# A change to a kernel

A Trainium2 kernel in raw Bass. Each change is traced through the code before it is run; then its result is given, and at the end why.

## The inputs

From the reference program:

~~~python
D_MODEL = 1024
BATCH = 1
SEQ = 512
DEPTH = 2
N_MIXERS = 2
N_NSA_LAYERS = (DEPTH + 1) // 2
N_RG_LAYERS = DEPTH // 2
EPS = 1e-6
NSA_HEADS = 16
NSA_GROUPS = 4
NSA_HPG = NSA_HEADS // NSA_GROUPS
HEAD_DIM = 64
CMP_STRIDE = 16
CMP_BLOCK = 2 * CMP_STRIDE
CMP_HIDDEN = 256
SEL_BLOCK = 64
SEL_TOP_N = 8
WINDOW = 512
Q_BLOCK = 128
N_BRANCH = 3
Q_DIM = NSA_HEADS * HEAD_DIM
KV_DIM = NSA_GROUPS * HEAD_DIM
NSA_IN = Q_DIM + 6 * KV_DIM + N_BRANCH * NSA_HEADS
RNN_WIDTH = 1408
RNN_BLOCKS = 16
RNN_BLOCK_W = RNN_WIDTH // RNN_BLOCKS
CONV_WIDTH = 4
RG_C = 8.0
FFN_HIDDEN = ((8 * D_MODEL // 3 + 255) // 256) * 256
N_ATTN_LAYERS = (DEPTH + 1) // 2
N_RWKV_LAYERS = DEPTH // 2
DA_HEADS = 8
DA_HEAD_DIM = D_MODEL // (2 * DA_HEADS)
DA_QBLOCK = 128
RMS_EPS = 1e-5
RW_HEAD = 64
RW_HEADS = D_MODEL // RW_HEAD
RW_DECAY_LORA = max(32, int(round(1.8 * D_MODEL ** 0.5 / 32)) * 32)
RW_AAA_LORA = max(32, int(round(1.8 * D_MODEL ** 0.5 / 32)) * 32)
RW_GN_EPS = 64e-5
def setup_inputs(seed=0):
    out = dict(first_inputs(seed))
    for name, value in second_inputs(seed + 1).items():
        if name != "x":
            out[name + "_2"] = value
    return out
def setup_inputs(seed=0):
    import zlib
    import numpy as np
    out = dict(_drawn_inputs(seed))
    spreads = {}
    factors = {'nsa_cmp_pos': 3.14,
     'nsa_q_gain': 5.862,
     'nsa_k_gain': 5.378,
     'rg_b_a': 8.0,
     'rg_b_x': 8.0,
     'attn_subln_g_2': 6.655,
     'rw_w1_2': 8.0,
     'rw_w2_2': 8.0,
     'rw_a0_2': 5.053,
     'rw_k_k_2': 7.627,
     'rw_k_a_2': 5.778,
     'rw_lnx_g_2': 21.73,
     'rw_lnx_b_2': 25.229,
     'moe_rg_b_2': 4.776,
     'moe_re_b_2': 6.945}
    for name, (base, spread) in spreads.items():
        noise = np.random.default_rng([zlib.crc32(name.encode()), seed]).standard_normal(out[name].shape)
        drawn = base * np.exp(spread * noise) if base else spread * noise
        out[name] = __import__('jax').numpy.asarray(drawn.astype(out[name].dtype))
    for name, factor in factors.items():
        out[name] = (out[name] * factor).astype(out[name].dtype)
    return out
~~~

## The kernel

This version passes the check below. Parts that the changes do not touch are left out, as marked.

~~~python
import math
from contextlib import ExitStack
import concourse.bass as bass
from concourse import mybir
F32 = mybir.dt.float32
F32R = mybir.dt.float32r
BF16 = mybir.dt.bfloat16
I32 = mybir.dt.int32
U32 = mybir.dt.uint32
P = 128
SEQ = 512
D = 1024
KD = D // P
TC = SEQ // P
HD = 64
FFN = 2816
RNN = 1408
RB = 16
RW = RNN // RB
KR = RNN // P
# ... lines 21 to 28 left out
        self.eng, self.sem, self.n, self.base = eng, sem, 0, None
    def link(self, ins):
        self.n += 1
        ins.then_inc(self.sem, 1)
        self.eng.wait_ge(self.sem, self.n if self.base is None else self.base + self.n)
        return ins
    def round(self, it, links):
        self.start, self.links = self.n, links
        self.base = it * links
# ... lines 38 to 41 left out
        self.base = None
# ... lines 43 to 63 left out
    def __init__(self, B, name, st, kt, cols, loads, tile=None):
# ... lines 65 to 70 left out
def dense(B, name, n, tiles, kt, kp, width, loads, x, act_body=None, dve_body=None, unrolled=False, xhi=None, xlo=None, is_split=False, pool_body=None, dve_head=None, norm=None, early=None, sp_tail=None, slots=None):
    nc, ACT, ALU = B.nc, B.ACT, B.ALU
    with ExitStack() as st:
# ... lines 74 to 82 left out
        ps = st.enter_context(nc.psum_tensor(name + "_ps", [P, 2 * tiles, SEQ], F32))
# ... lines 84 to 111 left out
        def _(pe):
            def products(i, slot, r):
# ... lines 114 to 121 left out
                for o, k in order:
                    cols = slice(o * width, (o + 1) * width)
# ... lines 124 to 210 left out
        last = B.nc.tensor.matmul(out[c * 32:(c + 1) * 32, 0:P], B.ones_d[:, 0:32], src[:, c * P:(c + 1) * P], start=(k == 0), stop=(k == KD - 1))
# ... lines 212 to 214 left out
        last = B.nc.tensor.matmul(out[:, c * P:(c + 1) * P], B.ident[:, 32 * c:32 * c + 1].broadcast_to([P, P]), rows, start=True, stop=True)
    return last
class RmsModulate:
    def __init__(self, B, name, st, gain, layer, part, scaled, rstd, summed_early=False):
        nc = B.nc
        self.summed_early = summed_early
        self.B, self.gain, self.layer, self.part, self.t, self.rstd = B, gain, layer, part, scaled, rstd
        self.coef = st.enter_context(nc.sbuf_tensor(name + "_coef", [P, KD], F32))
        self.ps = st.enter_context(nc.psum_tensor(name + "_ps", [P, SEQ], F32))
        self.act_squared, self.dve_squared = B.sem(name + "_act_squared"), B.sem(name + "_dve_squared")
        self.summed, self.rooted, self.coef_ready, self.inverted, self.spreaded, self.scaled = (B.sem(f"{name}_{s}") for s in (
            "summed", "rooted", "coef_ready", "inverted", "spreaded", "scaled"))
# ... lines 227 to 229 left out
        B = self.B
# ... lines 231 to 233 left out
        B = self.B
# ... lines 235 to 237 left out
        B = self.B
# ... lines 239 to 245 left out
    def spread(self, pe):
# ... lines 247 to 249 left out
        B = self.B
# ... lines 251 to 253 left out
        B = self.B
# ... lines 255 to 257 left out
        B, ALU = self.B, self.B.ALU
        B.nc.vector.scalar_tensor_tensor(out=self.coef[:], in0=B.modT[:, self.layer, self.part + 1], scalar=1.0,
                                         in1=B.cols(self.gain, self.layer * KD, KD), op0=ALU.add, op1=ALU.mult).then_inc(self.coef_ready, 1)
# ... lines 261 to 267 left out
        B, ALU = self.B, self.B.ALU
        B.nc.vector.scalar_tensor_tensor(out=self.t[:, k], in0=B.xT[:, k], scalar=self.coef[:, k:k + 1], in1=self.ps[:],
                                         op0=ALU.mult, op1=ALU.mult).then_inc(self.scaled, 1)
    def remainder(self, k, xlo, xhi):
        B, ALU = self.B, self.B.ALU
        return B.nc.vector.scalar_tensor_tensor(out=xlo, in0=self.t[:, k], scalar=B.modT[:, self.layer, self.part, k:k + 1],
                                                in1=xhi.bitcast(F32), op0=ALU.add, op1=ALU.subtract)
def constants(B, norm, early):
    nc, A = B.nc, B.A
    ACT, ALU = B.ACT, B.ALU
    with ExitStack() as st:
        ps = st.enter_context(nc.psum_tensor("c_ps", [P, 7, 512], F32))
        xrow = st.enter_context(nc.sbuf_tensor("c_xrow", [P, TC, D], F32))
        vrow = st.enter_context(nc.sbuf_tensor("c_vrow", [P, NV, P], F32))
        modw = st.enter_context(nc.sbuf_tensor("c_modw", [P, KD, 2 * D], F32))
        modrow = st.enter_context(nc.sbuf_tensor("c_modrow", [P, 512], F32))
        m_loaded = [B.sem(f"c_m_loaded{k}") for k in range(KD)]
        cond_ready, m_summed, m_rowed, m_turned, vec_ready = (B.sem("c_" + s) for s in ("cond_ready", "m_summed", "m_rowed", "m_turned", "vec_ready"))
# ... lines 286 to 288 left out
        B.cmp_mask = st.enter_context(nc.sbuf_tensor("c_cmp_mask", [P, TC, 32], F32))
        B.router_loaded = nc.alloc_semaphore("router_loaded")
        B.y_dram = nc.dram_tensor("expert_rows", (ROOM * BLK, D), F32, kind="Internal").ap()
        pool_chain, turned, taken, masks_zero = B.sem("c_pool_chain"), B.sem("c_turned"), B.sem("c_taken"), B.sem("c_masks_zero")
        block = st.enter_context(nc.Block())
        B.vec = {}
# ... lines 295 to 306 left out
        def _(sp):
# ... lines 308 to 310 left out
            sp.wait_ge(m_loaded[KD - 1], 16)
            early.load(sp)
        @block.vector
        def _(dve):
            nc.vector.memset(vrow[:], 0.0).then_inc(masks_zero, 1)
            nc.vector.memset(B.ones_d[:], 1.0 / D).then_inc(ones_ready, 1)
# ... lines 317 to 323 left out
            for u in range(4):
                dve.wait_ge(turned, u + 1)
                for q in range(2):
                    nc.vector.tensor_copy(B.xT[:, 2 * u + q], ps[:, (2 * u + q) % 4]).then_inc(taken, 1)
            dve.wait_ge(turned, 5)
# ... lines 329 to 331 left out
            dve.wait_ge(m_turned, 1)
            nc.vector.tensor_tensor(B.modT[:, 0, 0:2].rearrange("p a (h j) -> p (a h) j", j=4),
                                    psR.rearrange("p (j t x) -> p t j x", t=4, x=32)[:, :, :, 0],
                                    B.cols("ada_b", 0, 2 * KD).rearrange("p (t j) -> p t j", j=4), ALU.add)
        @block.scalar
        def _(act):
            act.dma_start(xrow[:], A["x"].rearrange("b (c p) d -> p (b c) d", p=P)).then_inc(x_loaded, 16)
            w = A["ada_w"][0].rearrange("(k p) n -> p k n", p=P)
            for k in range(KD):
                if k == 2:
                    act.wait_ge(v_loaded, 16 * len(dmas))
                act.dma_start(modw[:, k], w[:, k, 0:2 * D]).then_inc(m_loaded[k], 16)
            act.wait_ge(vec_ready, 1)
            nc.scalar.activation(B.cond[:], B.cols("c"), ACT.Silu).then_inc(cond_ready, 1)
# ... lines 346 to 348 left out
            act.wait_ge(m_summed, 1)
            nc.scalar.activation(modrow[:], psM, ACT.Copy).then_inc(m_rowed, 1)
        @block.gpsimd
        def _(pool):
            chain = Chain(pool, pool_chain)
            chain.link(nc.gpsimd.memset(B.ident[:], 0.0))
            chain.link(nc.gpsimd.affine_select(out=B.ident[:], in_=B.ident[:], compare_op=ALU.not_equal, fill=1.0,
# ... lines 356 to 363 stand in the diff
                                               base=-31, pattern=[[P, TC], [-16, 32]], channel_multiplier=1))
            nc.gpsimd.tensor_copy(B.ident_b[:], B.ident[:])
            nc.gpsimd.tensor_copy(B.causal_b[:], B.causal[:])
            nc.gpsimd.tensor_copy(B.cmp_mask_b[:], B.cmp_mask[:])
            for h in range(2):
# ... lines 369 to 376 stand in the diff
                                 (B.br[:, layer, 0:GROUPS], A["moe_rg_b_2"][layer:layer + 1, :]),
                                 (B.br[:, layer, GROUPS:], A["moe_re_b_2"][layer:layer + 1, :])):
                    pool.dma_start(dst, src).then_inc(B.router_loaded, 16)
        @block.tensor
        def _(pe):
            pe.wait_ge(x_loaded, 16)
            pe.wait_ge(pool_chain, 2)
            for u in range(4):
                if u >= 2:
                    pe.wait_ge(taken, 2 * (u - 1))
                for q in range(2):
                    k = 2 * u + q
                    for c in range(TC):
                        last = nc.tensor.transpose(ps[:, k % 4, c * P:(c + 1) * P], xrow[:, c, k * P:(k + 1) * P], B.ident[:])
                last.then_inc(turned, 1)
            pe.wait_ge(v_loaded, 16 * len(dmas))
            for tile in range(NV):
                last = nc.tensor.transpose(ps[:, 4 + tile // 4, (tile % 4) * P:(tile % 4 + 1) * P], vrow[:, tile, :], B.ident[:])
            last.then_inc(turned, 1)
            pe.wait_ge(cond_ready, 1)
            pe.wait_ge(ones_ready, 1)
            for k in range(KD):
                pe.wait_ge(m_loaded[k], 16)
# ... lines 400 to 404 left out
            last.then_inc(m_summed, 1)
            norm.spread(pe)
            pe.wait_ge(taken, KD)
            pe.wait_ge(m_rowed, 1)
            for j in range(4):
                last = nc.tensor.transpose(psR[:, j * P:(j + 1) * P], modrow[:, j * P:(j + 1) * P], B.ident[:])
            last.then_inc(m_turned, 1)
def add_mixed(B, layer, part, tiles=2):
# ... lines 413 to 419 left out
def ffn(B, layer):
    nc, A, ACT, ALU = B.nc, B.A, B.ACT, B.ALU
# ... lines 422 to 424 left out
    with ExitStack() as st:
        with ExitStack() as s2:
            normed = s2.enter_context(nc.sbuf_tensor(f"ffn{layer}_normed", [P, KD, SEQ], F32))
# ... lines 428 to 433 left out
        with ExitStack() as s2:
# ... lines 435 to 437 left out
            gated = s2.enter_context(nc.sbuf_tensor(f"ffn{layer}_silu", [P, 2, SEQ], F32))
# ... lines 439 to 458 left out
def nsa(B):
    nc, A, ACT, ALU = B.nc, B.A, B.ACT, B.ALU
# ... lines 461 to 471 left out
    with ExitStack() as st:
# ... lines 473 to 501 left out
        with ExitStack() as s2:
# ... lines 503 to 512 left out
            heads = s2.enter_context(nc.sbuf_tensor("cp_heads", [24, 12, P], F32R))
# ... lines 514 to 526 left out
            psO = s2.enter_context(nc.psum_tensor("cp_psO", [P, SEQ], F32))
# ... lines 528 to 534 left out
            turned, v_taken, squared, summed, rooted, root_inverted, q_scaled, inverted = (B.sem("cp_" + s) for s in (
                "turned", "v_taken", "squared", "summed", "rooted", "root_inverted", "q_scaled", "inverted"))
            gate_hi, gate_lo, gate_sums, gate_done, gated = (B.sem("cp_" + s) for s in ("gate_hi", "gate_lo", "gate_sums", "gate_done", "gated"))
            hidden, activated, w2_doubled, keys_made, keys_squared, keys_summed, keys_rooted, keys_taken, values_made = (B.sem("cp_" + s) for s in (
                "hidden", "activated", "w2_doubled", "keys_made", "keys_squared", "keys_summed", "keys_rooted", "keys_taken", "values_made"))
            spread, scaled, heads_ready, r_hi = (B.sem("cp_" + s) for s in ("spread", "scaled", "heads_ready", "r_hi"))
# ... lines 541 to 546 left out
            def _(pe):
# ... lines 548 to 582 left out
                for u in range(12):
                    pe.wait_ge(squared, u + 1)
                    nc.tensor.matmul(psS[0:24], B.half_in[:, u], sq[:, u % 4], start=(u == 0), stop=(u == 11)).then_inc(summed, 1)
# ... lines 586 to 590 left out
                pe.wait_ge(heads_ready, 1)
# ... lines 592 to 598 left out
                last.then_inc(gated, 1)
# ... lines 600 to 622 left out
            @block.scalar
            def _(act):
                def square(u):
# ... lines 626 to 632 stand in the diff
                    act.wait_ge(turned, v + 1)
                    nc.scalar.activation(vnat[:, :, v], turn[v].rearrange("p (c d) -> p c d", d=P), ACT.Copy).then_inc(v_taken, 1)
                for u in range(4, 12):
                    act.wait_ge(summed, u - 3)
                    square(u)
                act.wait_ge(summed, 12)
                nc.scalar.activation(rstd[:], psS[0:24], ACT.Sqrt, bias=B.eps_rms[0:24, 0:1]).then_inc(rooted, 1)
                act.wait_ge(gate_sums, 1)
                nc.scalar.activation(gT[:], psT[0:48], ACT.Sigmoid).then_inc(gate_done, 1)
                act.wait_ge(q_scaled, 1)
                nc.scalar.activation(rhi[:], rstd[:], ACT.Copy).then_inc(r_hi, 1)
                act.wait_ge(hidden, 1)
                nc.scalar.activation(hid[:], psR[0][:, :, 0:4 * NC], ACT.Silu).then_inc(activated, 1)
                act.wait_ge(gated, 1)
                for a in range(2):
                    for h in range(2):
                        nc.scalar.activation(gates[:, :, 4 * a:4 * a + 4, h], psG[:, :, (2 * a + h) * 12:(2 * a + h + 1) * 12].rearrange("p c (n b) -> p c n b", b=3), ACT.Copy)
# ... lines 650 to 652 left out
                nc.scalar.activation(ksq[:], psN, ACT.Sqrt, bias=B.eps_rms[:, 0:1]).then_inc(keys_rooted, 1)
# ... lines 654 to 659 left out
            def _(dve):
                chain = Chain(dve, chain_sem)
                def build_rows(v):
# ... lines 663 to 669 left out
                    if v == 0:
                        dve.wait_ge(turned, 4)
# ... lines 672 to 675 left out
                def scale(u):
                    t = HEADED[u]
                    dve.wait_ge(spread, u + 1)
# ... lines 679 to 704 left out
                for h in range(2):
                    half = slice(h * HD, (h + 1) * HD)
                    by_group = lambda T: T.rearrange("p (a h c) -> p a h c", a=2, h=2)[:, :, h]
                    last = nc.vector.scalar_tensor_tensor(out=kcz[half, :, h, 0:NC], in0=by_group(psO[half, 0:4 * NC]), scalar=B.cols("k_gain", 0, 1)[half],
# ... lines 709 to 721 left out
        dense(B, "nsa_out", 4, 2, KD, P, P, out_loads, None, dve_body=add_mixed(B, 0, 2), xhi=ohi, xlo=olo, is_split=True, early=early)
def nsa_attention(B, projT, kz, kcz, vnat, vcz, gates, ohi, olo, early):
    nc, A, ACT, ALU = B.nc, B.A, B.ACT, B.ALU
# ... lines 725 to 732 stand in the diff
        prob = sb("prob", [P, 2, 2, SEQ])
        probT = sb("probT", [P, 2, 2, SEQ])
        negm = sb("negm", [P, 2, 2])
        sums = sb("sums", [P, 2, 2])
        inv = sb("inv", [P, 2, 2])
# ... lines 738 to 740 left out
        modw = sb("modw", [P, KD, D])
        modrow = sb("modrow", [P, 256])
        psS = st.enter_context(nc.psum_tensor("na_psS", [P, 2, 2, SEQ], F32))
        psT = st.enter_context(nc.psum_tensor("na_psT", [P, 2, SEQ], F32))
        psO = st.enter_context(nc.psum_tensor("na_psO", [P, SEQ], F32))
        psC = st.enter_context(nc.psum_tensor("na_psC", [P, SEQ], F32))
        scored, maxed, exped, inverted, normed, turned = (B.sem("na_" + s) for s in ("scored", "maxed", "exped", "inverted", "normed", "turned"))
        taken = [B.sem(f"na_taken{h}") for h in range(2)]
        valued, hi_taken, out_taken = (B.sem("na_" + s) for s in ("valued", "hi_taken", "out_taken"))
        c_scored, c_shifted, c_exped, c_weighed, c_normed, c_turned, c_taken, c_valued, chain_sem = (
            B.sem("na_c_" + s) for s in ("scored", "shifted", "exped", "weighed", "normed", "turned", "taken", "valued", "chain"))
        m_loaded, m_summed, m_rowed, m_turned, m_added = (B.sem("na_m_" + s) for s in ("loaded", "summed", "rowed", "turned", "added"))
# ... lines 753 to 756 left out
        def _(sp):
            early.load(sp)
            for r, (layer, part) in enumerate(PARTS):
                if r:
                    sp.wait_ge(m_summed, r)
                sp.dma_start(modw[:], A["ada_w"][layer].rearrange("(k p) n -> p k n", p=P)[:, :, part * D:(part + 1) * D]).then_inc(m_loaded, 16)
        @block.tensor
        def _(pe):
# ... lines 765 to 815 left out
            def modulation_rows(r):
                pe.wait_ge(m_loaded, 16 * (r + 1))
                if r:
                    pe.wait_ge(m_added, r)
                for k in range(KD):
                    for t in range(4):
                        last = nc.tensor.matmul(psC[t * 32:(t + 1) * 32, 0:256], B.cond[:, k:k + 1].broadcast_to([P, 32]), modw[:, k, t * 256:(t + 1) * 256],
                                                start=(k == 0), stop=(k == KD - 1))
                last.then_inc(m_summed, 1)
            def turn_modulation(r):
                pe.wait_ge(m_rowed, r + 1)
                for c in range(2):
                    last = nc.tensor.transpose(psC[:, 256 + c * P:256 + (c + 1) * P], modrow[:, c * P:(c + 1) * P], B.ident[:])
                last.then_inc(m_turned, 1)
# ... lines 830 to 832 left out
            for u in range(U):
# ... lines 834 to 842 left out
                    turn_blocks(it)
                if l == 2:
                    value_blocks(it)
                    if rounds_of[it] > 0:
# ... lines 847 to 856 stand in the diff
            chain = Chain(dve, chain_sem)
            V = nc.vector
            wide = lambda ap: ap.unsqueeze(3).broadcast_to([P, 2, TC, 32])
            def top(v):
# ... lines 861 to 877 left out
            def invert(u):
                dve.wait_ge(exped, 2 * (u + 1))
                V.reciprocal(inv[:, u % 2], sums[:, u % 2]).then_inc(inverted, 1)
            def add_modulation(r):
                layer, part = PARTS[r]
                by_tile = lambda ap: ap.rearrange("p (t c) -> p t c", c=2)
                dve.wait_ge(m_turned, r + 1)
                V.tensor_tensor(by_tile(B.modT[:, layer, part]), turned_c.rearrange("p (c t j) -> p t c j", c=2, t=4)[:, :, :, 0],
                                by_tile(B.cols("ada_b", (layer * 6 + part) * KD, KD)), ALU.add).then_inc(m_added, 1)
# ... lines 887 to 889 left out
            for u in range(U):
# ... lines 891 to 901 left out
                dve.wait_ge(turned, 2 * (u + 1))
# ... lines 903 to 905 left out
                    V.tensor_tensor(olo[:, it - 1], psO[:], ohi[:, it - 1].bitcast(F32), ALU.subtract).then_inc(out_taken, 1)
                if l == 1:
                    dve.wait_ge(c_turned, it + 1)
# ... lines 909 to 916 stand in the diff
        def _(act):
            def exps(v):
                it, i, b = UNITS[v]
                act.wait_ge(maxed, v + 1)
                if v >= 2:
                    act.wait_ge(turned, 2 * (v - 1))
                for h in range(2):
                    nc.scalar.activation(prob[:, v % 2, h, 0:(i + 1) * P], psS[:, v % 2, h, 0:(i + 1) * P], ACT.Exp,
                                         bias=negm[:, v % 2, h:h + 1], accum_out=sums[:, v % 2, h:h + 1]).then_inc(exped, 1)
# ... lines 926 to 928 left out
            def take_rows(r):
                act.wait_ge(m_summed, r + 1)
                nc.scalar.activation(modrow[:], psC[:, 0:256], ACT.Copy).then_inc(m_rowed, 1)
            def take_out(it):
                act.wait_ge(valued, 8 * (it + 1))
                nc.scalar.activation(ohi[:, it], psO[:], ACT.Copy).then_inc(hi_taken, 1)
# ... lines 935 to 937 left out
            for u in range(U):
# ... lines 939 to 942 left out
                act.wait_ge(turned, 2 * u + 1)
                nc.scalar.activation(probT[:, u % 2, 0, 0:(i + 1) * P], psT[:, 0, 0:(i + 1) * P], ACT.Copy).then_inc(taken[0], 1)
                if l == 0 and it:
                    take_out(it - 1)
                if u + 2 < U:
                    if l == 6:
                        exps_of_blocks(it + 1)
# ... lines 950 to 957 stand in the diff
            for u in range(U):
                it, i, b = UNITS[u]
                pool.wait_ge(inverted, u + 1)
                for h in range(2):
                    part = prob[:, u % 2, h, 0:(i + 1) * P]
                    last = nc.gpsimd.tensor_scalar(part, part, inv[:, u % 2, h:h + 1], gates[:, i, it, h, 1 + b:2 + b], ALU.mult, ALU.mult)
                last.then_inc(normed, 1)
                if u % 8 == 0:
                    pool.wait_ge(c_weighed, it + 1)
                    nc.gpsimd.tensor_tensor(pc[:], pc[:], cs[:, 3].unsqueeze(3).broadcast_to([P, 2, TC, 32]), ALU.mult).then_inc(c_normed, 1)
def rg_lru(B):
    nc, A, ACT, ALU = B.nc, B.A, B.ACT, B.ALU
# ... lines 970 to 972 left out
    GROUP = 3
    with ExitStack() as st:
        yhi = st.enter_context(nc.sbuf_tensor("rg_yhi", [P, KR, SEQ], F32R))
        ylo = st.enter_context(nc.sbuf_tensor("rg_ylo", [P, KR, SEQ], F32R))
# ... lines 977 to 981 left out
        conv = scope.enter_context(nc.sbuf_tensor("rg_conv", [P, KR, SEQ], F32))
        inner = scope.enter_context(nc.sbuf_tensor("rg_inner", [P, 2, SEQ], F32))
# ... lines 984 to 986 left out
        band = scope.enter_context(nc.sbuf_tensor("rg_band", [P, 2, (3 * KR - 2) * P], F32))
# ... lines 988 to 999 left out
        tanhed, gelued, convolved, conv_chain, cubed, band_zeroed, band_loaded = (
            B.sem("rg_" + s) for s in ("tanhed", "gelued", "convolved", "conv_chain", "cubed", "band_zeroed", "band_loaded"))
# ... lines 1002 to 1004 left out
        def gelu_product(dve, i):
            dve.wait_ge(tanhed, i + 1)
            nc.vector.scalar_tensor_tensor(out=gT[:, i], in0=inner[:, i % 2], scalar=1.0, in1=gT[:, i], op0=ALU.add, op1=ALU.mult).then_inc(gelued, 1)
        def take(i, slot, ps):
# ... lines 1009 to 1012 left out
            if i >= 2:
                act.wait_ge(gelued, i - 1)
# ... lines 1015 to 1020 left out
        def convolve(dve, i, slot, ps):
            def link(k, ins):
                ins.then_inc(conv_chain, 1)
                dve.wait_ge(conv_chain, i * 4 + (k + 2))
# ... lines 1025 to 1030 left out
            nc.vector.scalar_tensor_tensor(out=conv[:, i], in0=tap(3), scalar=B.cols("rg_conv_w", i + 3 * KR, 1), in1=conv[:, i], op0=ALU.mult, op1=ALU.add).then_inc(convolved, 1)
            link(3, nc.vector.tensor_scalar(inner[:, slot], inner[:, slot], 0.044715, 1.0, ALU.mult, ALU.add))
            nc.vector.tensor_tensor(inner[:, slot], inner[:, slot], gT[:, i], ALU.mult).then_inc(cubed, 1)
        def load_band(pool):
            nc.gpsimd.memset(band[:], 0.0).then_inc(band_zeroed, 1)
            pool.wait_ge(band_zeroed, 1)
            for g, name in enumerate(("rg_w_a", "rg_w_x")):
                for n, t, at, end in pieces:
                    c = band_at(t, t) + n * RW - t * P
                    pool.dma_start(band[at - t * P:end - t * P, g, c:c + RW], A[name][0, n, at - n * RW:end - n * RW, :]).then_inc(band_loaded, 16)
# ... lines 1041 to 1043 left out
        dense(B, "rg_in", KR, 2, KD, P, P,
              lambda w, i: [(w[:, :, 0:P], w_in[:, :, i * P:(i + 1) * P]),
                            (w[:, :, P:2 * P], w_in[:, :, i * P + RNN:(i + 1) * P + RNN])],
              None, act_body=take, dve_body=convolve, xhi=xhi, xlo=xlo, unrolled=True, norm=RmsModulate(B, "n1_1", x_scope, "norm1_g", 1, 0, gT[:, 0:KD], conv[:, KR - 1]), pool_body=load_band, dve_head=pad, slots=(came[:].rearrange("p (k n) -> p k n", k=KD), in_second[:]))
        x_scope.close()
        with ExitStack() as s2:
            sb = lambda name, shape: s2.enter_context(nc.sbuf_tensor("rga_" + name, shape, F32))
            a = sb("a", [P, 2 * GROUP, SEQ])
            th = sb("th", [P, 2 * GROUP, SEQ])
# ... lines 1053 to 1059 stand in the diff
                "products", "decayed", "squared", "widened", "rooted", "scanned", "y_ready", "y_split"))
            groups = [range(0, 3), range(3, 6), range(6, 9), range(9, KR)]
            block = s2.enter_context(nc.Block())
            SL = 2 * GROUP
# ... lines 1064 to 1080 stand in the diff
                act.wait_ge(lam_ready, 1)
                nc.scalar.activation(t[:, 2], t[:, 1], ACT.Exp, scale=-1.0).then_inc(lam_exp, 1)
                act.wait_ge(decay_ready, 1)
                def finish(group):
                    for j in group:
                        nc.scalar.activation(a[:, j % SL], a[:, j % SL], ACT.Exp, scale=decay[:, 1, j:j + 1]).then_inc(decayed, 1)
                    for j in group:
                        act.wait_ge(widened, j + 1)
                        nc.scalar.activation(th[:, j % SL], th[:, j % SL], ACT.Sqrt).then_inc(rooted, 1)
                def split(group):
                    for j in group:
                        act.wait_ge(y_ready, j + 1)
                        nc.scalar.activation(yhi[:, j], conv[:, j], ACT.Copy).then_inc(y_split, 1)
                for m, group in enumerate(groups):
                    for j in group:
# ... lines 1096 to 1112 stand in the diff
                for group in groups:
                    for j in group:
                        pool.wait_ge(gated, 2 * j + 2)
                        pool.wait_ge(multiplied, min(2 * (j + 2), 2 * KR))
                        nc.gpsimd.tensor_tensor(conv[:, j], ig[:, j % GROUP], conv[:, j], ALU.mult).then_inc(products, 1)
                    for j in group:
# ... lines 1119 to 1121 left out
                        nc.gpsimd.tensor_tensor(q[:, j % 2], a[:, j % SL], a[:, j % SL], ALU.mult).then_inc(squared, 1)
            @block.vector
            def _(dve):
                chain = Chain(dve, chain_sem)
                lam = B.cols("rg_lam")
                chain.link(nc.vector.tensor_scalar(t[:, 0], lam, -1.0, None, ALU.mult))
                nc.vector.tensor_tensor(t[:, 1], t[:, 0], lam, ALU.max).then_inc(lam_ready, 1)
                gelu_product(dve, KR - 1)
# ... lines 1130 to 1141 left out
                def split(group):
                    for j in group:
                        dve.wait_ge(y_split, j + 1)
                        nc.vector.tensor_tensor(ylo[:, j], conv[:, j], yhi[:, j].bitcast(F32), ALU.subtract)
                for m, group in enumerate(groups):
                    if m:
                        split(groups[m - 1])
                    for j in group:
                        dve.wait_ge(squared, j + 1)
                        nc.vector.scalar_tensor_tensor(out=th[:, j % SL], in0=q[:, j % 2], scalar=1.0, in1=th[:, j % SL], op0=ALU.add, op1=ALU.mult).then_inc(widened, 1)
                    for j in group:
                        dve.wait_ge(rooted, j + 1)
                        dve.wait_ge(products, j + 1)
                        chain.link(nc.vector.tensor_tensor(conv[:, j], conv[:, j], th[:, j % SL], ALU.mult))
                        nc.vector.tensor_tensor_scan(conv[:, j], a[:, j % SL], conv[:, j], 0.0, ALU.mult, ALU.add).then_inc(scanned, 1)
                        dve.wait_ge(scanned, j + 1)
# ... lines 1158 to 1163 stand in the diff
ALPHA = (2 * 2) ** 0.25
def add_deepnorm(B):
    nc, ALU = B.nc, B.ALU
# ... lines 1167 to 1170 left out
class LayerNorm:
    def __init__(self, B, name, gain, bias, layer, sq, rows, sums, squares):
        self.B, self.gain, self.bias, self.layer = B, gain, bias, layer
        self.sq, self.mean, self.rstd, self.sums, self.squares = sq, rows[:, 0:P], rows[:, P:2 * P], sums, squares
        self.summed, self.mean_taken, self.averaged, self.centred, self.squared, self.varied = (B.sem(f"{name}_{s}") for s in (
            "summed", "mean_taken", "averaged", "centred", "squared", "varied"))
        self.rooted, self.inverted, self.spreaded, self.scaled, self.normed = (B.sem(f"{name}_{s}") for s in (
            "rooted", "inverted", "spreaded", "scaled", "normed"))
    def sum(self, pe):
        B = self.B
        for k in range(KD):
            last = sum_by_chunk(B, self.sums, B.xT[:, k], k)
        last.then_inc(self.summed, 1)
# ... lines 1184 to 1189 left out
    def spread(self, pe):
        pe.wait_ge(self.inverted, 1)
        spread_chunks(self.B, self.squares, self.rstd).then_inc(self.spreaded, 1)
    def square(self, act):
        B, nc, ACT = self.B, self.B.nc, self.B.ACT
        act.wait_ge(self.summed, 1)
        nc.scalar.activation(self.mean, self.sums[:, 0:P], ACT.Copy).then_inc(self.mean_taken, 1)
# ... lines 1197 to 1199 left out
    def root(self, act):
        B, nc, ACT = self.B, self.B.nc, self.B.ACT
        act.wait_ge(self.varied, 1)
        nc.scalar.activation(self.rstd, self.squares[:, 0:P], ACT.Sqrt, bias=B.eps_ln[:, 0:1]).then_inc(self.rooted, 1)
    def affine(self, act):
        B, nc, ACT = self.B, self.B.nc, self.B.ACT
        for k in range(KD):
            act.wait_ge(self.scaled, k + 1)
            nc.scalar.activation(B.xT[:, k], B.xT[:, k], ACT.Identity, bias=B.cols(self.bias, self.layer * KD + k, 1),
                                 scale=B.cols(self.gain, self.layer * KD + k, 1)).then_inc(self.normed, 1)
    def centre(self, dve):
        B, nc, ALU = self.B, self.B.nc, self.B.ALU
# ... lines 1212 to 1218 left out
        B, nc, ALU = self.B, self.B.nc, self.B.ALU
# ... lines 1220 to 1223 left out
def diff_attention(B):
    nc, A, ACT, ALU = B.nc, B.A, B.ACT, B.ALU
# ... lines 1226 to 1229 left out
    N = KD * TC
    LAST = TC - 1
    with ExitStack() as st:
# ... lines 1233 to 1236 left out
        with ExitStack() as s2:
# ... lines 1238 to 1249 left out
            psO = s2.enter_context(nc.psum_tensor("da_psO", [P, TC, P], F32))
            psV = s2.enter_context(nc.psum_tensor("da_psV", [P, TC, P], F32))
            scored, maxed, exped, combined, turned, taken, valued, o_taken, squared, v_turned, v_taken = (B.sem("da_" + x) for x in (
                "scored", "maxed", "exped", "combined", "turned", "taken", "valued", "o_taken", "squared", "v_turned", "v_taken"))
            summed, varied, rooted, scaled, o_turned, hi_taken, lo_taken, lam_prod, lam_summed, lam_exp, chain_sem = (B.sem("da_" + x) for x in (
# ... lines 1255 to 1336 left out
            def _(act):
                def exps(v):
# ... lines 1339 to 1341 left out
                    for c in range(2):
                        nc.scalar.activation(prob[:, v % 2, c, 0:keys(v)], psS[:, v % 2, c, 0:keys(v)], ACT.Exp,
                                             bias=negm[:, v % 2, c:c + 1], accum_out=sums[:, c, v:v + 1]).then_inc(exped, 1)
# ... lines 1345 to 1462 left out
BLK = 32
MAXB = EXPERTS + 2 * SEQ // BLK
ROOM = MAXB + 4
UNITS = 10
PARTS = 3
def norm_moe(B, layer, gain, bias):
    nc, A, ACT, ALU = B.nc, B.A, B.ACT, B.ALU
    N = f"moe{layer}_"
# ... lines 1471 to 1473 left out
    KH = HID // P
    with ExitStack() as st:
        sb = lambda s, name, shape, dt=F32: s.enter_context(nc.sbuf_tensor(N + name, shape, dt))
# ... lines 1477 to 1480 left out
        with ExitStack() as s2:
# ... lines 1482 to 1488 left out
            before = sb(s2, "before", [P, P])
# ... lines 1490 to 1511 left out
            gated, h = (scratch[:, c:c + P].rearrange("p (a n) -> p a n", a=2) for c in (KD * BLK + P, KD * BLK + 2 * P))
# ... lines 1513 to 1515 left out
            ps = s2.enter_context(nc.psum_tensor(N + "ps", [P, 8, 512], F32))
# ... lines 1517 to 1521 left out
            summed, mean_taken, averaged, centred, squared, varied, rooted, inverted, spreaded = (B.sem(N + s) for s in (
# ... lines 1523 to 1567 left out
            def _(pool):
# ... lines 1569 to 1572 left out
                chain.link(nc.gpsimd.affine_select(out=before[:], in_=before[:], compare_op=ALU.is_ge, fill=1.0, base=0,
                                                   pattern=[[-1, P]], channel_multiplier=1))
# ... lines 1575 to 1592 left out
            def _(pe):
# ... lines 1594 to 1637 left out
                def expert_block(b, e):
                    pe.wait_ge(x_ready, b + 2)
                    for a in range(2):
                        for k in range(KD):
                            cols = ring[:, (PARTS * e + k // KH) % UNITS, k % KH].rearrange("p (g a m j i) -> p a j g m i", g=2, a=2, m=2, j=4)[:, a]
# ... lines 1643 to 1812 left out
        with ExitStack() as s2:
# ... lines 1814 to 1816 left out
            weighed, summed, turned = (B.sem(N + "c_" + s) for s in ("weighed", "summed", "turned"))
# ... lines 1818 to 1843 left out
def combine_and_store(B, N, y_dram, dest, gate):
    nc, ACT, ALU = B.nc, B.ACT, B.ALU
    with ExitStack() as st:
        sb = lambda name, shape: st.enter_context(nc.sbuf_tensor(N + "e_" + name, shape, F32))
        yg, xr, sq, done = sb("yg", [P, 2, TC, D]), sb("xr", [P, TC, D]), sb("sq", [P, D]), sb("done", [P, TC, D])
        gain, bias = sb("gain", [P, D]), sb("bias", [P, D])
        total, less, spare, root, rstd, shift = (sb(x, [P, TC]) for x in ("total", "less", "spare", "root", "rstd", "shift"))
        ps = st.enter_context(nc.psum_tensor(N + "e_ps", [P, 8, 512], F32))
        got = [[B.sem(f"{N}e_got{k}{c}") for c in range(TC)] for k in range(2)]
        rows_loaded, turned, x_taken, joined, summed, centre_ready, squared, rooted, inverted, normed, gained, finished, stored = (
# ... lines 1854 to 1933 left out
def rwkv_operands(B, AR, K, Bt, Vn, bonus, scale, l_dram, xt_dram, x_dram):
    nc, A, ACT, ALU = B.nc, B.A, B.ACT, B.ALU
    At, R, S = AR[:, 0], AR[:, 1], AR[:, 1]
# ... lines 1937 to 1942 left out
    with ExitStack() as st:
        sb = lambda s, name, shape, dt=F32: s.enter_context(nc.sbuf_tensor("ro_" + name, shape, dt))
# ... lines 1945 to 1964 left out
        inv = sb(st, "inv", [16, SEQ])
        ps = st.enter_context(nc.psum_tensor("ro_ps", [P, 8, SEQ], F32))
        proj, psO, psB, psV = ps[:, 0:2], ps[:, 2:4], ps[:, 2:4], ps[:, 6:8].rearrange("p q (c d) -> p q c d", d=HD)
# ... lines 1968 to 1975 left out
        keyed, k_taken, squared, summed, rooted, inverted, spread = (B.sem("ro_" + x) for x in (
# ... lines 1977 to 2023 left out
        def _(pe):
# ... lines 2025 to 2027 left out
            def inner(q):
# ... lines 2029 to 2040 left out
            def sum_squares(u):
                pe.wait_ge(squared, u + 1)
                nc.tensor.matmul(psN, B.half_in[:, u, 0:16], sq[:, u % 2], start=(u == 0), stop=(u == KD - 1)).then_inc(summed, 1)
            def spread_norm(u):
                pe.wait_ge(inverted, 1)
                if u >= 2:
# ... lines 2047 to 2053 stand in the diff
                    last = nc.tensor.matmul(psK[:, u, :, c], rk[:, u % 2, c * P:(c + 1) * P], B.head_mean[:, 0::HD], start=True, stop=True)
                last.then_inc(bonus_summed, 1)
            def turn_values(u):
                pe.wait_ge(v_copied, u + 1)
                if u >= 2:
                    pe.wait_ge(v_taken, u - 1)
                for c in range(NCH):
                    for h in range(2):
                        half = slice(h * HD, (h + 1) * HD)
                        last = nc.tensor.matmul(psV[half, u % 2, c], V[:, u % 2, c * CH:(c + 1) * CH], B.ident[:, half], start=True, stop=True)
# ... lines 2064 to 2333 left out
    nc, A, ACT, ALU = B.nc, B.A, B.ACT, B.ALU
    w_o = A["rw_w_o_2"][0].rearrange("(k p) n -> p k n", p=P)
    with ExitStack() as st:
        sb = lambda s, name, shape, dt=F32: s.enter_context(nc.sbuf_tensor("rw_" + name, shape, dt))
# ... lines 2338 to 2340 left out
        Bt = sb(st, "B", [P, KD, SEQ])
# ... lines 2342 to 2364 left out
def rwkv_result(B, AR, K, Vn, bonus, mixed_g, g_w1, ohi, olo, early):
    nc, A, ACT, ALU = B.nc, B.A, B.ACT, B.ALU
# ... lines 2367 to 2370 left out
    with ExitStack() as st:
        sb = lambda name, shape: st.enter_context(nc.sbuf_tensor("rwy_" + name, shape, F32))
# ... lines 2373 to 2375 left out
        ps = st.enter_context(nc.psum_tensor("rwy_ps", [P, 4, SEQ], F32))
        psO = st.enter_context(nc.psum_tensor("rwy_psO", [P, 2, SEQ], F32))
        psH = st.enter_context(nc.psum_tensor("rwy_psH", [RP, 2, SEQ], F32))
        sem = lambda name: B.sem("rwy_" + name)
        w2_loaded, gain_loaded, hidden, activated, produced, gate_taken = sem("w2_loaded"), sem("gain_loaded"), sem("hidden"), sem("activated"), sem("produced"), sem("gate_taken")
        summed, centred, squared, varied, rooted, chain_sem = sem("summed"), sem("centred"), sem("squared"), sem("varied"), sem("rooted"), sem("chain")
        valued, gained, scaled, added, turned, gated, hi_done = sem("valued"), sem("gained"), sem("scaled"), sem("added"), sem("turned"), sem("gated"), sem("hi_done")
# ... lines 2383 to 2565 left out
def wkv(B, AR, K, Bt, Vn, scale, l_dram, xt_dram, x_dram, bonus, mixed_g, tmp, g_w1):
    nc, ACT, ALU = B.nc, B.ACT, B.ALU
    A, R = 0, 1
    PQ, N = 4, 2 * NCH
# ... lines 2570 to 2574 left out
    with ExitStack() as st:
        sb = lambda name, shape: st.enter_context(nc.sbuf_tensor("wkv_" + name, shape, F32))
# ... lines 2577 to 2586 left out
        ps = st.enter_context(nc.psum_tensor("wkv_ps", [P, 8, SEQ], F32))
        sem = lambda name: B.sem("wkv_" + name)
# ... lines 2589 to 2592 left out
        prod_done, turned, masked, bk_taken = sem("prod_done"), sem("turned"), sem("masked"), sem("bk_taken")
# ... lines 2594 to 2815 left out
def build(nc, A, out):
    B = Build()
    B.nc, B.A, B.out = nc, A, out
    B.ACT, B.ALU = mybir.ActivationFunctionType, mybir.AluOpType
    held = []
    def sem(name):
        held.append(nc.alloc_semaphore(name))
        return held[-1]
    B.sem = sem
# ... lines 2825 to 2828 left out
    B.recycle = recycle
# ... lines 2830 to 2844 left out
    B.upper_copies = ("nsa_q_gain", "nsa_k_gain")
    B.vector_rows = [t0, t1, t2, t3, [flat("ada_b")]]
    def cols(name, start=0, n=None):
        name = {"q_gain": "nsa_q_gain", "k_gain": "nsa_k_gain"}.get(name, name)
        tile, at, count = B.vec[name]
        n = count if n is None else n
        return B.vecT[:, tile * P + at + start:tile * P + at + start + n]
    B.cols = cols
    B.gate_col = lambda layer, part, k: B.modT[:, layer, part, bass.ds(k, 1)]
    with ExitStack() as st:
        def sb(name, shape, dt=F32):
            return st.enter_context(nc.sbuf_tensor(name, shape, dt))
        B.xT = sb("xT", [P, KD, SEQ])
        B.ident = sb("ident", [P, P])
        B.ones_d = sb("ones_d", [P, P])
        B.ones_p = sb("ones_p", [P, P])
        B.ones = sb("ones", [P, P])
        B.head_mean = sb("head_mean", [P, P])
        B.causal = sb("causal", [P, P])
        B.ident_b = sb("ident_b", [P, P], BF16)
# ... lines 2865 to 2871 stand in the diff
        B.wr = sb("wr", [P, 2, KD, GROUPS + EXPERTS])
        B.br = sb("br", [1, 2, GROUPS + EXPERTS])
        B.eps_rms = sb("eps_rms", [P, 1])
        B.eps_ln = sb("eps_ln", [P, 1])
        B.eps_gn = sb("eps_gn", [P, 1])
# ... lines 2877 to 2885 left out
_INS = ["x", "c", "ada_w", "ada_b", "norm1_g", "norm2_g", "nsa_w_in", "nsa_w_out", "nsa_cmp_pos", "nsa_cmp_w1",
        "nsa_cmp_w2", "nsa_q_gain", "nsa_k_gain", "rg_w_in", "rg_conv_w", "rg_conv_b", "rg_w_a", "rg_b_a", "rg_w_x",
        "rg_b_x", "rg_lam", "rg_w_out", "ffn_w_in", "ffn_w_out", "ln1_g_2", "ln1_b_2", "ln2_g_2", "ln2_b_2",
# ... lines 2889 to 2898 left out
    arrays, A = {}, {}
# ... lines 2900 to 2902 left out
        A[name] = nc.dram_tensor(f"in_{name}", a.shape, _mybir.dt.from_np(a.dtype), kind="ExternalInput").ap()
# ... lines 2904 to 2907 left out
~~~

## The check

Each version is built for the chip and then run in the instruction-level simulator with its race detector on. The run must end, and the outputs must be finite and agree with the reference within bounds. A version can fail by a data race, a semaphore race, a deadlock, NaN or inf, wrong values, a read of memory that it has not written, or a refusal by the build. The simulator fills memory that was never written with NaN and refuses most reads of bytes that still belong to an earlier tile. The race detector takes semaphore waits and drains, with what follows from them, as order. Queue order serves between TensorE's matmuls and transposes, except in the row-tile case below; on another engine it does not order a compute instruction's write after an earlier compute instruction's read, whatever the distance. It also counts as data races, when nothing orders them, two engines on one PSUM bank and 32-partition quadrant, reads included; two matmuls from different row tiles of one tiling mode into one bank and quadrant; and two Pool instructions in which different Q7 cores both read or both write the same 16 partitions, the cores being counted from each operand's start partition. A wait on an engine's compute instruction covers its earlier compute instructions. Most reads of SBUF or PSUM bytes last written under another tensor's name are refused, padding included.

## Change 1, to the kernel above

~~~diff
--- before.py
+++ after.py
@@ -356,8 +356,7 @@
                                                base=0, pattern=[[-1, P]], channel_multiplier=1))
             nc.gpsimd.memset(B.causal[:], 0.0)
             nc.gpsimd.memset(B.cmp_mask[:], 0.0)
-            nc.gpsimd.memset(B.half_in[:], 0.0)
-            chain.link(nc.gpsimd.memset(B.half_out[:], 0.0))
+            chain.link(nc.gpsimd.memset(B.half_in[:], 0.0))
             chain.link(nc.gpsimd.affine_select(out=B.causal[:], in_=B.causal[:], compare_op=ALU.is_ge, fill=NEG,
                                                base=0, pattern=[[-1, P]], channel_multiplier=1))
             chain.link(nc.gpsimd.affine_select(out=B.cmp_mask[:], in_=B.cmp_mask[:], compare_op=ALU.is_ge, fill=NEG,
@@ -369,8 +368,6 @@
                 chain.link(nc.gpsimd.affine_select(out=B.half_in[64 * h:64 * h + 64], in_=B.half_in[64 * h:64 * h + 64],
                                         compare_op=ALU.not_equal, fill=1.0 / HD, base=h,
                                         pattern=[[2, 12], [-1, 24]], channel_multiplier=0))
-            chain.link(nc.gpsimd.affine_select(out=B.half_out[:], in_=B.half_out[:], compare_op=ALU.not_equal, fill=1.0,
-                                               base=0, pattern=[[-2, 12], [-1, 2], [0, 64]], channel_multiplier=1))
             for layer in range(2):
                 for dst, src in ((B.wr[:, layer, :, 0:GROUPS], A["moe_rg_w_2"][layer].rearrange("(k p) n -> p k n", p=P)),
                                  (B.wr[:, layer, :, GROUPS:], A["moe_re_w_2"][layer].rearrange("(k p) n -> p k n", p=P)),
@@ -626,7 +623,7 @@
                     nc.scalar.activation(sq[:, u % 4], projT[:, HEADED[u]], ACT.Square).then_inc(squared, 1)
                 act.wait_ge(small_loaded, 48)
                 nc.scalar.activation(whi_g[:], wg[:], ACT.Copy).then_inc(gate_hi, 1)
-                nc.scalar.activation(heads[:], B.half_out[:].rearrange("r u h d -> r u (h d)"), ACT.Copy).then_inc(heads_ready, 1)
+                nc.scalar.activation(heads[:].rearrange("r u (h d) -> r u h d", h=2), B.half_out, ACT.Copy).then_inc(heads_ready, 1)
                 for u in range(4):
                     square(u)
                 for v in range(4):
@@ -725,8 +722,8 @@
     X = mybir.AxisListType.X
     UNITS = [(it, i, b) for it in range(8) for i in range(TC) for b in range(2)]
     U = len(UNITS)
-    PARTS = [(0, p) for p in range(2, 6)] + [(1, p) for p in range(6)]
-    rounds_of = [0, 2, 2, 2, 1, 1, 1, 1]
+    PARTS = [(0, p) for p in range(2, 6)] + [(1, p) for p in range(2)]
+    rounds_of = [0, 1, 1, 1, 1, 1, 1, 0]
     first_round = [sum(rounds_of[:it]) for it in range(8)]
     with ExitStack() as st:
         sb = lambda name, shape, dt=F32: st.enter_context(nc.sbuf_tensor("na_" + name, shape, dt))
@@ -847,10 +844,6 @@
                         modulation_rows(first_round[it])
                 if l == 3 and rounds_of[it] > 0:
                     turn_modulation(first_round[it])
-                if l == 4 and rounds_of[it] > 1:
-                    modulation_rows(first_round[it] + 1)
-                if l == 5 and rounds_of[it] > 1:
-                    turn_modulation(first_round[it] + 1)
             value(U - 1)
         @block.vector
         def _(dve):
@@ -909,8 +902,6 @@
                     V.tensor_copy(pcT[:].rearrange("p h q -> p (h q)"), turned_c).then_inc(c_taken, 1)
                 if l == 3 and rounds_of[it] > 0:
                     add_modulation(first_round[it])
-                if l == 5 and rounds_of[it] > 1:
-                    add_modulation(first_round[it] + 1)
             dve.wait_ge(hi_taken, 8)
             V.tensor_tensor(olo[:, 7], psO[:], ohi[:, 7].bitcast(F32), ALU.subtract).then_inc(out_taken, 1)
         @block.scalar
@@ -950,8 +941,6 @@
                     exps(u + 2)
                 if l == 2 and rounds_of[it] > 0:
                     take_rows(first_round[it])
-                if l == 4 and rounds_of[it] > 1:
-                    take_rows(first_round[it] + 1)
             take_out(7)
         @block.gpsimd
         def _(pool):
@@ -1053,7 +1042,13 @@
             ig = sb("ig", [P, GROUP, SEQ])
             q = sb("q", [P, 2, SEQ])
             t = sb("t", [P, 6, KR])
-            ps = s2.enter_context(nc.psum_tensor("rga_ps", [P, 8, SEQ], F32))
+            modw = sb("modw", [P, 2, 2 * D])
+            ps = s2.enter_context(nc.psum_tensor("rga_ps", [P, 6, SEQ], F32))
+            ps_m = s2.enter_context(nc.psum_tensor("rga_psM", [P, 2, SEQ], F32))
+            m_loaded = [B.sem(f"rga_m_loaded{s}") for s in range(2)]
+            m_summed, m_rowed, m_turned = (B.sem("rga_m_" + s) for s in ("summed", "rowed", "turned"))
+            modrow = inner
+            ada_w = A["ada_w"][1].rearrange("(k p) n -> p k n", p=P)
             chain_sem, multiplied, gated, tanhed_a, lam_ready, lam_exp, decay_ready = (
                 B.sem("rga_" + s) for s in ("chain", "multiplied", "gated", "tanhed", "lam_ready", "lam_exp", "decay_ready"))
             products, decayed, squared, widened, rooted, scanned, y_ready, y_split = (B.sem("rga_" + s) for s in (
@@ -1064,17 +1059,41 @@
             @block.sync
             def _(sp):
                 early.load(sp)
+                for m in range(2 * KD):
+                    if m >= 2:
+                        sp.wait_ge(m_summed, m - 1)
+                    sp.dma_start(modw[:, m % 2], ada_w[:, m // 2, (1 + m % 2) * 2 * D:(2 + m % 2) * 2 * D]).then_inc(m_loaded[m % 2], 16)
             @block.tensor
             def _(pe):
+                def modulation_rows(m):
+                    k, h = m // 2, m % 2
+                    pe.wait_ge(m_loaded[h], 16 * (k + 1))
+                    for t in range(4):
+                        last = nc.tensor.matmul(ps_m[t * 32:(t + 1) * 32, h], B.cond[:, k:k + 1].broadcast_to([P, 32]), modw[:, h, t * 512:(t + 1) * 512],
+                                                start=(k == 0), stop=(k == KD - 1))
+                    last.then_inc(m_summed, 1)
+                def turn_modulation():
+                    pe.wait_ge(m_rowed, 1)
+                    pe.wait_ge(gated, 2 * KR)
+                    for h in range(2):
+                        for j in range(4):
+                            last = nc.tensor.transpose(ps[:, h, j * P:(j + 1) * P], modrow[:, h, j * P:(j + 1) * P], B.ident[:])
+                    last.then_inc(m_turned, 1)
                 for j in range(KR):
-                    if j >= 4:
-                        pe.wait_ge(gated, 2 * (j - 3))
+                    if j >= 3:
+                        pe.wait_ge(gated, 2 * (j - 2))
                     near = [u for u in (j - 1, j, j + 1) if 0 <= u < KR]
                     for g in range(2):
                         for u in near:
                             at = band_at(u, j)
-                            last = nc.tensor.matmul(ps[:, 2 * (j % 4) + g], band[:, g, at:at + P], conv[:, u], start=(u == near[0]), stop=(u == near[-1]))
+                            last = nc.tensor.matmul(ps[:, 2 * (j % 3) + g], band[:, g, at:at + P], conv[:, u], start=(u == near[0]), stop=(u == near[-1]))
                         last.then_inc(multiplied, 1)
+                    if 3 <= j < KR - 1:
+                        modulation_rows(2 * (j - 3))
+                        modulation_rows(2 * (j - 3) + 1)
+                for m in range(2 * (KR - 4), 2 * KD):
+                    modulation_rows(m)
+                turn_modulation()
             @block.scalar
             def _(act):
                 gelu_tanh(act, KR - 1)
@@ -1096,17 +1115,20 @@
                         if j >= SL:
                             act.wait_ge(scanned, j - SL + 1)
                         act.wait_ge(multiplied, 2 * j + 1)
-                        nc.scalar.activation(a[:, j % SL], ps[:, 2 * (j % 4)], ACT.Sigmoid, bias=B.cols("rg_b_a", j, 1)).then_inc(gated, 1)
+                        nc.scalar.activation(a[:, j % SL], ps[:, 2 * (j % 3)], ACT.Sigmoid, bias=B.cols("rg_b_a", j, 1)).then_inc(gated, 1)
                         act.wait_ge(multiplied, 2 * j + 2)
                         if j >= GROUP:
                             act.wait_ge(products, j - GROUP + 1)
-                        nc.scalar.activation(ig[:, j % GROUP], ps[:, 2 * (j % 4) + 1], ACT.Sigmoid, bias=B.cols("rg_b_x", j, 1)).then_inc(gated, 1)
+                        nc.scalar.activation(ig[:, j % GROUP], ps[:, 2 * (j % 3) + 1], ACT.Sigmoid, bias=B.cols("rg_b_x", j, 1)).then_inc(gated, 1)
                         act.wait_ge(gated, 2 * j + 1)
                         nc.scalar.activation(th[:, j % SL], a[:, j % SL], ACT.Tanh, scale=decay[:, 0, j:j + 1]).then_inc(tanhed_a, 1)
                     act.wait_ge(tanhed_a, group[-1] + 1)
                     if m:
                         split(groups[m - 1])
                     finish(group)
+                act.wait_ge(tanhed, KR)
+                act.wait_ge(gelued, KR)
+                nc.scalar.activation(modrow[:], ps_m[:], ACT.Copy).then_inc(m_rowed, 1)
                 split(groups[-1])
             @block.gpsimd
             def _(pool):
@@ -1158,6 +1180,11 @@
                         nc.vector.scalar_tensor_tensor(out=conv[:, j], in0=conv[:, j], scalar=0.5, in1=gT[:, j], op0=ALU.mult, op1=ALU.mult).then_inc(y_ready, 1)
                 dve.wait_ge(y_ready, KR)
                 split(groups[-1])
+                dve.wait_ge(m_turned, 1)
+                for h in range(2):
+                    nc.vector.tensor_tensor(B.modT[:, 1, 2 + 2 * h:4 + 2 * h].rearrange("p a (h j) -> p (a h) j", j=4),
+                                            ps[:, h].rearrange("p (j t x) -> p t j x", t=4, x=32)[:, :, :, 0],
+                                            B.cols("ada_b", (8 + 2 * h) * KD, 2 * KD).rearrange("p (t j) -> p t j", j=4), ALU.add)
         scope.close()
         dense(B, "rg_out", KD, 1, KR, P, P,
               out_loads, None, dve_body=add_mixed(B, 1, 2, tiles=1), xhi=yhi, xlo=ylo, is_split=True, early=early)
@@ -2047,7 +2074,9 @@
                     pe.wait_ge(finished, u - 1)
                 else:
                     pe.wait_ge(out_taken, 2 * KD)
-                nc.tensor.matmul(psB[:, u % 2], B.half_out[0:16, u].rearrange("r h d -> r (h d)"), inv[:], start=True, stop=True).then_inc(spread, 1)
+                for h in range(2):
+                    last = nc.tensor.matmul(psB[h * HD:(h + 1) * HD, u % 2], B.ident[0:16, 2 * u + h:2 * u + h + 1].broadcast_to([16, HD]), inv[:], start=True, stop=True)
+                last.then_inc(spread, 1)
             def sum_bonus(u):
                 pe.wait_ge(bonused, u + 1)
                 for c in range(TC):
@@ -2865,7 +2894,7 @@
         B.causal_b = sb("causal_b", [P, P], BF16)
         B.cmp_mask_b = sb("cmp_mask_b", [P, TC, 32], BF16)
         B.half_in = sb("half_in", [P, 12, 24])
-        B.half_out = sb("half_out", [24, 12, 2, 64])
+        B.half_out = B.ident[0:24, 0:24].rearrange("r (u h) -> r u h", h=2).unsqueeze(3).broadcast_to([24, 12, 2, HD])
         B.vecT = sb("vecT", [P, NV * P])
         B.cond = sb("cond", [P, KD])
         B.modT = sb("modT", [P, 2, 6, KD])
~~~

### Trace

1. Hunks, in order.
 - `constants` (Pool): the `B.half_out` memset goes, and the `B.half_in` memset takes its `chain.link`.
 - `constants`: the `half_out` affine_select goes, one `pool_chain` link fewer.
 - `nsa`: `heads` is copied from the new `B.half_out` view through a 4-D pattern.
 - `nsa_attention`: `PARTS` shrinks from 10 to 6 rounds, `rounds_of` changes, and the second rounds (PE, Vector, Scalar) go.
 - `rg_lru` allocation: `modw` [P, 2, 2D]; `rga_ps` drops to 6 banks; `rga_psM` has 2; two `m_loaded`, plus `m_summed`, `m_rowed`, `m_turned`; `modrow = inner`.
 - `rg_lru` SP: 16 loads. PE: slots `j % 3`, 16 `modulation_rows`, one turn.
 - `rg_lru` Scalar: `j % 3`, and a copy of `ps_m` to `modrow`. Vector: two adds into `B.modT[:, 1, 2:6]`.
 - `rwkv_operands`: the `half_out` matmul becomes two half-height matmuls from `B.ident`.
 - `build`: `half_out` becomes a view of `ident`.

2. Pool chain in `constants`. Are the unlinked memsets still covered? The wait behind `chain.link(nc.gpsimd.memset(B.half_in[:], 0.0))` covers the earlier `causal` and `cmp_mask` memsets, since a wait on an engine's compute instruction covers its earlier compute instructions. The link count before this point is unchanged. PE's `pe.wait_ge(pool_chain, 2)` concerns the two `ident` links, which stay. The removed affine_select was the last link, with only router DMAs behind it. Closed.

3. The `half_out` view. The old fill put 1.0 where r - 2u - h = 0. The view reads `ident[r, 2u + h]`, which is 1.0 exactly there. `ident[0:24, 0:24]` split as (u h) with h=2 gives [24, 12, 2], then a step-0 dim of 64. The output `heads` splits P = 128 into (2, 64). Partition plus three free dims fits a 4-D pattern, and a repeated source element is harmless. `ident` is written in `constants`, under its own name. Closed.

4. `rwkv_operands`. For h=0 and 1 the output is `psB[0:64]` and `psB[64:128]`, K=16, M=64. The result is `inv[2u + h]` on each half, and for u=7, h=1 the column is 15, inside 0:16. Could the second start clear the first result? The halves are quadrants 0-1 and 2-3, so by the Trainium skill's PSUM page the zero region of one does not touch the other. Both have their rows starting at partition 0, so they are not different row tiles. `spread` is incremented on the second, once per u as before. Closed.

5. `nsa_attention`. `rounds_of = [0, 1, 1, 1, 1, 1, 1, 0]` sums to 6 = len(`PARTS`), and `first_round` = [0, 0, 1, 2, 3, 4, 5, 6]. At it=1, r=0: SP has loaded without a wait, PE sums at l=2, Scalar takes rows at l=2, PE turns at l=3, Vector adds at l=3. At it=4, r=3: PE waits `m_added` 3, given at it=3, l=3. At it=6, r=5: `m_loaded` 96, the sixth load. it=7 has none. The removed second rounds lose their producers and waits together on all three engines. Each `modrow` rewrite follows `m_summed` r+1, behind PE's wait for `m_added` r, behind `m_turned` r. The parts made are (0, 2..5), (1, 0) and (1, 1). The `rg_in` norm uses layer 1 part 0 and the following scale part 1, so they are ready. Other `psC` waits are in lines left out.

6. Space in `rg_lru`. `modw` adds 2*2048*4 = 16384 B per partition, and `half_out` returned 12*2*64*4 = 6144 B, so growth is 10240 B. Lines 977 to 986 are partly left out, so no total can be formed. PSUM stays at 6 + 2 = 8 banks.

7. SP and PE loading. m=0 and 1 go out at once. For m=2, `sp.wait_ge(m_summed, 1)` means m=0 has been consumed, the same slot. For m=15 the wait is 14, so m=13 is done. Each `m_loaded[h]` has one DMA in flight, and PE waits 16*(k+1). PE runs m=0,1 after j=3, m=6,7 after j=6, m=12,13 after j=9, then m=14,15 in the tail, `range(14, 16)`. The columns are (1+h)*2D to (2+h)*2D, parts 2-3 and 4-5. The bits are cleared at k=0 only, per bank h and quadrant t, one group in each. The loads do not wait on PE beyond consumed slots, so no cycle shows here. Closed.

8. The three-slot ring. For j=3, PE waits `gated` 2, j=0 done. For j=10 it waits 16, j=7 done, and 7 % 3 = 10 % 3 = 1. Scalar reads banks 2*(j % 3) and +1. The turn at the end writes banks 0 and 1, last used by j=9, and waits `gated` 22. Closed.

9. Scalar's copy of `ps_m`. Is the last accumulation ordered before the read?
 - Write: `modulation_rows(14)` and `(15)` into `ps_m`, banks h=0 and 1, all four quadrants, with `last.then_inc(m_summed, 1)`.
 - Read: `nc.scalar.activation(modrow[:], ps_m[:], ACT.Copy).then_inc(m_rowed, 1)`.
 - Waits directly before: `act.wait_ge(tanhed, KR)` and `act.wait_ge(gelued, KR)`. Both concern the gelu tail and `inner`. Neither comes from PE.
 - `m_summed` is new in this diff. Its only waiter is SP, `sp.wait_ge(m_summed, m - 1)`, whose largest value is 14. Left-out lines are unchanged and cannot name it.

10. Could another wait carry the order? Scalar's latest wait on PE is `act.wait_ge(multiplied, 2 * j + 2)` with j=10, value 22. That increment sits on the j=10 matmuls. Those follow m=13 in the PE queue, so the wait covers m=0..13. But m=14 and 15 are issued after them. `finish` waits `widened`, fed by Vector from `squared`, fed by Pool. Pool waits `gated` and `multiplied` capped at `2 * KR` = 22. Through all of these the knowledge of PE stops at the j=10 products. PE's first later signal Scalar could depend on is `m_turned`, which itself waits `m_rowed`. So the copy is unordered with eight k=7 matmuls on both banks. By the Trainium skill's PSUM page, a TensorE write and a ScalarE read on one bank and quadrant together is also a collision. The finding is a data race, present on every schedule, because the missing edge does not depend on timing.

11. Remaining places. `modrow = inner`: the gelu tail is the last user of `inner` in the printed lines, and `gelued` 11 covers its Vector read. The turn gives `ps[c, h, j*128 + t*32 + x]` = column t*512 + j*128 + c, and the Vector view (t, j) matches tile 4t + j. `ada_b` starts at 8*KD and 10*KD, layer 1 parts 2 and 4. Vector waits `m_turned` 1. These close. If the copy ran early, parts 2 to 5 would lack the k=7 term and be wrong too, but that depends on timing.

12. Weighing. The rewritten views, the ring of three and the layout all hold. Space is unknown but shows no fault. The missing order between the m=14,15 matmuls and the Scalar read of `rga_psM` is certain and precedes any comparison of values. The forecast is a data race.

Verdict before the run: it fails with a data race (chance of passing: 4 in 100).

### Result

The version failed with a data race.

~~~text
PsumBankConflict: PSUM bank conflict (core 0): Activation READ(rga_psM) and the earlier PE WRITE(rga_psM) both use PSUM bank 6, partitions 0-31, and nothing orders them: the earlier instruction is PE instruction #4581 and engine Activation is only synchronized with PE instructions through #4580.
Prior Instruction I-6961 :  PE Matmult wait:S[rga_m_loaded0]>=128 out=[dt.float32@rga_psM_set:[[1024, 32], [1, 512]]] in=[dt.float32@rga_modw_set:[[4096, 128], [1, 512]], dt.float32@cond_set+7:[[8, 128], [0, 32]]] start_tensor_calc=False stop_tensor_calc=True tile_size=(128, 32) tile_position=(0, 0) 
Current Instruction I-7123 : ACT Activation wait:S[rg_gelued]>=11 out=[dt.float32@rg_inner_set:[[1024, 128], [1, 1024]]] in=[dt.float32@rga_psM_set:[[1024, 128], [1, 1024]], 0, 1, 0] func=ActivationFunctionType.Copy  update:S[rga_m_rowed]++1
~~~

## Trying a fix

Steps 9 and 10 found this fault. PE instruction #4581, waiting for `rga_m_loaded0` at 128, is the first matmul of `modulation_rows(14)`; Activation is synchronized only through #4580, the last j=10 product. The copy of `ps_m` needs a wait for `m_summed` at `2 * KD`.

~~~diff
--- before.py
+++ after.py
@@ -1129,4 +1129,5 @@
                 act.wait_ge(tanhed, KR)
                 act.wait_ge(gelued, KR)
+                act.wait_ge(m_summed, 2 * KD)
                 nc.scalar.activation(modrow[:], ps_m[:], ACT.Copy).then_inc(m_rowed, 1)
                 split(groups[-1])
~~~

`m_summed` is raised once per call of `modulation_rows`, 16 in all, so the wait covers both banks in every quadrant. PE reaches the sixteenth without needing `m_rowed`, so no cycle arises. SP's largest wait is 14, and its loads need only consumed slots. What remains is a second fault hidden by the first: an order of `inner` or of the turn's banks 0 and 1 that rests on left-out lines. The printed waits cover these. Chance of passing: 88 in 100.

The patched version passed the check.

The run confirms that the wait for `m_summed` at 16 supplies the missing order and that the printed waits hold in the simulator; the patched version was not run on a chip. The patch cures the fault. It gives up the overlap of the copy with the tail matmuls, which was unsafe. `split(groups[-1])`, queued behind the copy, now starts after them too, though it does not read their banks. The try's sentence "The printed waits cover these" went too far: waits in left-out lines could not be checked; the passing run settled them in the simulator. The printed code shows no other place to mend.

## Why change 1 failed

The rule is that two engines on one PSUM bank and 32-partition quadrant need an order between them. It comes from the stated check and the Trainium skill's PSUM page. Before the change `ps_m` did not exist: PE wrote `rga_ps` alone in this block, and each Scalar read of it waited on `multiplied` for its own product.

A chip is exposed too (not run): by that page an overlap raises `PSUM_COLLISION` and mostly gives the reader wrong data, and an early copy would miss the k = 7 term. Whether a given run overlaps depends on timing.

The trace in hindsight. The forecast of a data race was right. Steps 9 and 10 decided it: Scalar has no wait on `m_summed`, and it knows PE only through `multiplied` 22. The eight unordered matmuls recount correctly as 2 * 4.

Step 10 has one false sentence: "PE's first later signal Scalar could depend on is `m_turned`". PE raises `m_summed` to 15 and 16 before that, and the patched version waits on 16. The conclusion stands, since the failing code never waits there.

The patched version settles the open doubt of step 6 on space: it builds. It also clears, in the simulator, the `psC` waits that step 5 left to unprinted lines. The missing k = 7 term of step 11 is the same fault and is gone with the repair.

To carry over. When an accumulation is spread through another loop on TensorE with a tail after it, check that the reader on another engine is ordered after the last tail matmul, by a wait for its increment or for a later one that covers it; a wait on the host loop's own products does not cover matmuls issued after them.
